# A change to a kernel

A Trainium2 kernel in Tile. Each change is traced through the code before it is run; then its result is given, and at the end why.

## The inputs

From the reference program:

~~~python
D_MODEL = 1024
BATCH = 1
SEQ = 256
DEPTH = 2
DEC_BATCH = 1
DEC_SEQ = 512
PAST_LEN = 128
M_HEADS = 4
M_QK_DIM = 256
M_V_DIM = 256
M_CHUNK = 128
M_IN = 2 * M_HEADS * M_QK_DIM + 2 * M_HEADS * M_V_DIM + 4 * M_HEADS
A_HEADS = 16
A_KV_HEADS = 4
A_GROUP = A_HEADS // A_KV_HEADS
A_HEAD_DIM = 64
WINDOW = 128
A_BLOCK = 128
A_SPAN = A_BLOCK + 2 * WINDOW
A_IN = A_HEADS * A_HEAD_DIM + 2 * A_KV_HEADS * A_HEAD_DIM
NUM_BUCKETS = 32
MAX_DISTANCE = 128
D_FF = 2816
CONV_WIDTH = 3
EPS = 1e-6
N_MIXERS = 2
N_MLSTM_LAYERS = (DEPTH + 1) // 2
N_ATTN_LAYERS = DEPTH // 2
kernel_name = 'hybrid_mlstm_swa_convffn_encoder'
_drawn_inputs = setup_inputs
def setup_inputs(seed: int = 0) -> dict:
    key = jax.random.key(seed)
    ks = jax.random.split(key, 24)
    nrm = lambda k, shape, s: jax.random.normal(k, shape, jnp.float32) * s
    d = D_MODEL
    ig_bias = nrm(ks[6], (N_MLSTM_LAYERS, 2, 1, M_HEADS), 0.1)
    f_bias = 3.0 + 3.0 * jax.random.uniform(ks[7], (N_MLSTM_LAYERS, 2, 1, M_HEADS), jnp.float32)
    b_gate = jnp.concatenate([ig_bias, f_bias], axis=2).reshape(N_MLSTM_LAYERS, 4 * M_HEADS)
    return {
        'x_prompt': nrm(ks[0], (BATCH, SEQ, d), 1.0),
        'x_sample': nrm(ks[1], (DEC_BATCH, DEC_SEQ, d), 1.0),
        'c_prompt': nrm(ks[2], (BATCH, d), 1.0),
        'c_sample': nrm(ks[3], (DEC_BATCH, d), 1.0),
        'adaln_w': nrm(ks[4], (DEPTH, d, 6 * d), 0.5 * d ** -0.5),
        'adaln_b': nrm(ks[5], (DEPTH, 6 * d), 0.02),
        'norm_g': 1.0 + nrm(ks[8], (DEPTH, 2, d), 0.05),
        'mlstm_w_in': nrm(ks[9], (N_MLSTM_LAYERS, d, M_IN), d ** -0.5),
        'mlstm_b_gate': b_gate,
        'mlstm_head_g': 1.0 + nrm(ks[10], (N_MLSTM_LAYERS, M_HEADS, M_V_DIM), 0.05),
        'mlstm_w_out': nrm(ks[11], (N_MLSTM_LAYERS, M_HEADS * M_V_DIM, d), (M_HEADS * M_V_DIM) ** -0.5),
        'attn_w_in': nrm(ks[12], (N_ATTN_LAYERS, d, A_IN), d ** -0.5),
        'attn_sink': nrm(ks[13], (N_ATTN_LAYERS, A_HEADS), 0.5),
        'attn_w_out': nrm(ks[14], (N_ATTN_LAYERS, A_HEADS * A_HEAD_DIM, d), (A_HEADS * A_HEAD_DIM) ** -0.5),
        'rel_bias': nrm(ks[15], (NUM_BUCKETS, A_HEADS), 0.5),
        'ffn_w_up': nrm(ks[16], (DEPTH, d, 2 * D_FF), d ** -0.5),
        'ffn_conv_w': nrm(ks[17], (DEPTH, CONV_WIDTH, 2 * D_FF), CONV_WIDTH ** -0.5),
        'ffn_conv_b': nrm(ks[18], (DEPTH, 2 * D_FF), 0.02),
        'ffn_w_down': nrm(ks[19], (DEPTH, D_FF, d), D_FF ** -0.5),
        'final_g': 1.0 + nrm(ks[20], (d,), 0.05),
    }
def setup_inputs(seed=0):
    import zlib
    import numpy as np
    out = dict(_drawn_inputs(seed))
    spreads = {}
    factors = {'mlstm_head_g': 6.641, 'attn_sink': 40.988, 'rel_bias': 2.807, 'ffn_conv_b': 7.192}
    for name, (base, spread) in spreads.items():
        noise = np.random.default_rng([zlib.crc32(name.encode()), seed]).standard_normal(out[name].shape)
        drawn = base * np.exp(spread * noise) if base else spread * noise
        out[name] = __import__('jax').numpy.asarray(drawn.astype(out[name].dtype))
    for name, factor in factors.items():
        out[name] = (out[name] * factor).astype(out[name].dtype)
    return out
~~~

## The kernel

This version passes the check below. Parts that the changes do not touch are left out, as marked.

~~~python
from contextlib import contextmanager
import numpy as np
import concourse.bacc as bacc
import concourse.bass as bass
import concourse.tile as tile
from concourse import mybir
from concourse.bass_utils import run_bass_kernel_spmd
F32 = mybir.dt.float32
R = mybir.dt.float32r
AF = mybir.ActivationFunctionType
ALU = mybir.AluOpType
P = 128
D = 1024
KC = D // P
T = 768
SEQS = ((256, 768), (0, 256))
SAMPLE, PROMPT = (256, 768, 0), (0, 256, 1)
RANGES = ((256, 512, 0), (512, 768, 0), PROMPT)
H = T // 2
HALVES = ((0, H, None), (H, T, None))
GAP = 4
TG = T + GAP
DEPTH = 2
FF = 2816
FC = FF // P
NPART = FC // 2
EPS = 1e-6
LAG = 3
HELD = float("inf")
BIG = 1.0e30
WINDOW = 128
NG = 0
AB = NG + 32
CW = AB + 96
CB = CW + 264
HG = CB + 88
FG = HG + 8
SK = FG + 8
BG = SK + 16
CT = BG + 2
NCST = CT + 16
ID = 0
MF = ID + P
MB = MF + P
OH = MB + P
NKC = OH + 512
U_MIN = 0
U_MOUT = 16
U_AIN = 20
U_AOUT = 26
U_FFN = 30
N_UNITS = U_FFN + DEPTH * NPART * 3
PAIRED = (0, 4, 1, 5, 2, 6, 3, 7)
def col(t):
    return t + (GAP if t >= 256 else 0)
def pieces(c0, c1):
    return [(max(c0, s0), min(c1, s1), q) for q, (s0, s1) in enumerate(SEQS) if max(c0, s0) < min(c1, s1)]
class Norm:
    def __init__(self, net, xt, rng, apply, pool_adds=True):
        self.net, self.xt, self.rng, self.apply = net, xt, rng, apply
        self.n = rng[1] - rng[0]
        self.sums = []
        self.add = net.nc.gpsimd.tensor_tensor if pool_adds else net.nc.vector.tensor_tensor
    def x(self, c):
        return self.xt[c // 4][:, c % 4, self.rng[0] : self.rng[1]]
    def square(self, c):
        net = self.net
        sq = net.tmp([P, self.n])
        net.nc.scalar.activation(sq, self.x(c), AF.Square)
        self.sums.append(sq)
        if 2 <= len(self.sums) and self.count < KC - 1:
            acc = self.sums[0]
            self.add(acc, acc, self.sums.pop(), ALU.add)
        self.count += 1
    count = 0
    def stages(self):
# ... lines 77 to 83 left out
        r = net.nt.tile([P, nb], F32, tag="nr", name=net.nm("nr"), bufs=3)
# ... lines 85 to 93 left out
    def run(self):
        for c in range(KC):
            self.square(c)
        for _ in self.stages():
            pass
class Net:
    def __init__(self, tc, ctx, io):
        self.tc, self.nc, self.io = tc, tc.nc, io
        pool = lambda n, **k: ctx.enter_context(tc.tile_pool(name=n, bufs=1, **k))
        self.cp = pool("consts")
        self.hp = pool("acts")
        self.stg = pool("stage")
        self.big = pool("big")
        self.nt = pool("normtmp")
# ... lines 108 to 113 left out
    def start(self, rng, gen):
        self.pend.append([next(gen), rng, gen])
    def tick(self, us):
        for p in list(self.pend):
            if p[0] is not HELD:
                p[0] -= us
            if p[0] <= 0:
                p[0] = next(p[2], None)
                if p[0] is None:
                    self.pend.remove(p)
    def advance(self, rng, until=None):
        for p in list(self.pend):
            while p[1] == rng and p[0] != until:
                p[0] = next(p[2], None)
                if p[0] is None:
                    self.pend.remove(p)
                if until is None:
                    break
    def ready(self, rng):
        for p in list(self.pend):
            if p[1][0] < rng[1] and rng[0] < p[1][1]:
                for _ in p[2]:
                    pass
                self.pend.remove(p)
    def nm(self, s):
        self.n += 1
        return f"{s}_{self.n}"
    @contextmanager
    def banks(self, fixed):
        with self.tc.tile_pool(name="ps", bufs=1, space=bass.MemoryType.PSUM) as self.pb:
            self.bank = [self.pb.tile([P, 512], F32, name=self.nm("ps")) for _ in range(4)] if fixed else None
            yield
    def ps(self):
        if self.bank is None:
            return self.pb.tile([P, 512], F32, tag="ps", name=self.nm("ps"), bufs=4)
        self.turn += 1
        return self.bank[self.turn % 4]
    def pa(self):
        return self.psp.tile([P, 512], F32, tag="pa", name=self.nm("pa"), bufs=4)
    def slab(self, shape, dt=F32):
        return self.big.tile(shape, dt, tag="slab", name=self.nm("slab"), bufs=6)
    def tmp(self, shape, dt=F32):
        return self.nt.tile(shape, dt, tag="nt", name=self.nm("nt"), bufs=8)
    def cst(self, col, n=1):
        return self.cstt[:, col : col + n]
    def mm(self, out, lhsT, rhs, start, stop):
        self.nc.tensor.matmul(out, lhsT, rhs, start=start, stop=stop)
    def fp_copy_split(self, hi, lo, src, scale=None):
        nc = self.nc
        if scale is None:
            nc.scalar.copy(hi, src)
            nc.vector.tensor_tensor(lo, src, hi.bitcast(F32), ALU.subtract)
        else:
            nc.scalar.activation(hi, src, AF.Copy, scale=scale)
            nc.vector.scalar_tensor_tensor(lo, src, scale, hi.bitcast(F32), ALU.mult, ALU.subtract)
    def raw(self, src):
        t = self.stg.tile([P, 1024], F32, tag="raw", name=self.nm("raw"), bufs=4)
        self.nc.sync.dma_start(t, src)
        return t
    def load(self, u, h):
        return self.raw(self.io["w"][u, :, h * 1024 : (h + 1) * 1024])
    def split(self, src):
        hi = self.stg.tile([P, 1024], R, tag="whi", name=self.nm("whi"), bufs=3)
        lo = self.stg.tile([P, 1024], R, tag="wlo", name=self.nm("wlo"), bufs=3)
        self.fp_copy_split(hi, lo, src)
        return hi, lo
    def halves(self, u):
        for h in range(2):
            yield h, self.split(self.load(u, h))
    def step(self, gen, n=1):
        for _ in range(n):
            next(gen, None)
    def gemmT(self, w, q, act=None):
        for o in self.gemmT_steps(w, q, act):
            pass
        self.tick((5.2, 2.6)[q])
        return o
    def gemmT_steps(self, w, q, act=None):
        s0, s1 = SEQS[q]
        wh, wl = (t.rearrange("p (k m) -> p k m", k=KC) for t in w)
        ps = self.ps()
        o = ps[:, : s1 - s0]
        for k in range(KC):
            if act is None:
                ah, al = self.hh[:, k, s0:s1], self.hl[:, k, s0:s1]
            else:
                ah, al = act(k, s0, s1)
            self.mm(o, wh[:, k], ah, k == 0, False)
            self.mm(o, wh[:, k], al, False, False)
            self.mm(o, wl[:, k], ah, False, k == KC - 1)
            yield o
    def window(self, items):
        bank = {}
        for rng in RANGES:
            self.ready(rng)
            c0, c1, q = rng
            s0, s1 = SEQS[q]
            for i, (w, consume) in enumerate(items):
                if (i, q) not in bank:
                    bank[i, q] = self.pa() if q else self.ps()
                wh, wl = (t.rearrange("p (k m) -> p k m", k=KC) for t in w)
                o = bank[i, q][:, c0 - s0 : c1 - s0]
                for k in range(KC):
                    ah, al = self.hh[:, k, c0:c1], self.hl[:, k, c0:c1]
                    self.mm(o, wh[:, k], ah, k == 0, False)
                    self.mm(o, wh[:, k], al, False, False)
                    self.mm(o, wl[:, k], ah, False, k == KC - 1)
                self.tick(2.6)
                if c1 == s1:
                    consume(q, bank[i, q][:, : s1 - s0])
    def gemmN(self, u, evac):
        ws = []
        for _, (hi, lo) in self.halves(u):
            ws.append((hi.rearrange("p (k m) -> p k m", k=4), lo.rearrange("p (k m) -> p k m", k=4)))
        for t in range(T // P):
            ps = self.ps()
            o = ps[:, :256]
            for k in range(KC):
                wh, wl = ws[k // 4]
                ah, al = self.hh[:, k, t * P : (t + 1) * P], self.hl[:, k, t * P : (t + 1) * P]
                self.mm(o, ah, wh[:, k % 4], k == 0, False)
                self.mm(o, al, wh[:, k % 4], False, False)
                self.mm(o, ah, wl[:, k % 4], False, k == KC - 1)
            evac(t, o)
    def setup(self):
        nc, io, cp = self.nc, self.io, self.cp
        self.cstt = cp.tile([P, NCST], F32, name="cstt")
        nc.sync.dma_start(self.cstt, io["cst"])
        self.kct = cp.tile([P, 3 * P], F32, name="kct")
        nc.sync.dma_start(self.kct[:, :P], io["kc"][:, :P])
        self.ident = self.kct[:, ID : ID + P]
        self.ones = cp.tile([P, P], F32, name="ones")
        nc.vector.memset(self.ones, 1.0)
        self.inv = cp.tile([P, 2], F32, name="inv")
        nc.vector.memset(self.inv, 1.0 / D)
        self.mhalf = cp.tile([P, 8], F32, name="mhalf")
        nc.vector.memset(self.mhalf, -0.5)
        self.silc = cp.tile([P, KC, 32], F32, name="silc")
        nc.vector.memset(self.silc, 0.0)
        nc.scalar.activation(
            self.silc[:, :, 0:2], self.cst(CT, 16).rearrange("p (k s) -> p k s", s=2), AF.Silu
        )
        self.mod = [cp.tile([P, 48, 2], F32, name=f"mod{l}") for l in range(DEPTH)]
        self.gain = [[cp.tile([P, KC, 2], F32, name=f"gain{l}{i}") for i in range(2)] for l in range(DEPTH)]
        self.ncw = cp.tile([P, 264], F32, name="ncw")
        nc.vector.tensor_scalar(self.ncw, self.cst(CW, 264), -1.0, None, ALU.mult)
        self.zh = self.hp.tile([P, 4, 4, H], R, name="zh")
        self.zl = self.hp.tile([P, 4, 4, H], R, name="zl")
        flat = lambda z: z.rearrange("p a b c -> p (a b c)").rearrange("p (k t) -> p k t", k=KC)
        self.hh, self.hl = flat(self.zh), flat(self.zl)
    def load_x(self, src, ranges=RANGES, xt=None):
        xt = xt or [self.slab([P, 4, T]) for _ in range(2)]
        for c0, c1, _ in ranges:
            for i in range(2):
                self.nc.sync.dma_start(xt[i][:, :, c0:c1], src[:, 4 * i : 4 * i + 4, c0:c1])
        return xt
    def save_x(self, xt, dst, rng):
        c0, c1, _ = rng
        for i in range(2):
            self.nc.sync.dma_start(dst[:, 4 * i : 4 * i + 4, c0:c1], xt[i][:, :, c0:c1])
    def adaln(self, l, th, first=False):
        nc = self.nc
        ps = self.ps()
        hold = None
        for k in range(KC):
            part = []
            for h in range(2):
                c0 = th * 2048 + h * 1024
                src = self.io["adaln_w"][l, k * P : (k + 1) * P, c0 : c0 + 1024]
                if k < 2 or not first:
                    part.append(self.raw(src))
                    continue
                z = (2 * k + h - 4) % 3
                if z == 0:
                    hold = self.slab([P, 3, 1024])
                part.append(hold[:, z])
                nc.sync.dma_start(part[h], src)
            for g in range(4):
                self.mm(
                    ps[32 * g : 32 * g + 32, :],
                    self.silc[:, k, :],
                    part[g // 2][:, (g % 2) * 512 : (g % 2 + 1) * 512],
                    k == 0,
                    k == KC - 1,
                )
            if k < KC - 1:
                yield
        sb = [self.tmp([P, 256]) for _ in range(2)]
        nc.vector.tensor_copy(sb[0], ps[:, :256])
        nc.scalar.copy(sb[1], ps[:, 256:])
        pt = self.ps()
        for b in range(4):
            nc.tensor.transpose(
                pt[:, b * P : (b + 1) * P], sb[b // 2][:, (b % 2) * P : (b % 2 + 1) * P], self.ident
            )
        src = pt.rearrange("p (b g s) -> p g b s", b=4, g=4)[:, :, :, 0:2]
        dst = self.mod[l][:, th * 16 : (th + 1) * 16, :].rearrange("p (g b) s -> p g b s", g=4)
        ab = self.cst(AB + 48 * l + 16 * th, 16).rearrange("p (g b) -> p g b", g=4)
        for s in range(2):
            nc.vector.tensor_tensor(dst[:, :, :, s], src[:, :, :, s], ab, ALU.add)
        i = {0: 0, 2: 1}.get(th)
        if i is not None:
            c0 = 8 if i == 0 else 32
            for s in range(2):
                nc.vector.scalar_tensor_tensor(
                    self.gain[l][i][:, :, s],
                    self.mod[l][:, c0 : c0 + 8, s],
                    1.0,
                    self.cst(NG + (2 * l + i) * 8, 8),
                    ALU.add,
                    ALU.mult,
                )
        yield
    def adaln_v(self, l, pool):
        nc = self.nc
        stt = nc.vector.scalar_tensor_tensor
        rows = [(grp, k) for grp in range(6) for k in range(KC)]
        fetch = lambda grp, k: self.raw(
            self.io["adaln_w"][l, k * P : (k + 1) * P, grp * 1024 : (grp + 1) * 1024]
        )
        raw = fetch(*rows[0])
        yield
        for grp, k in rows:
            if k == 0:
                acc = pool.tile([P, 2, 1024], F32, tag="ada", name=self.nm("ada"), bufs=1)
            row = raw
            if (grp, k) != rows[-1]:
                raw = fetch(*rows[grp * KC + k + 1])
            for s in range(2):
                w = self.silc[:, k, s : s + 1]
                if k == 0:
                    nc.vector.tensor_scalar(acc[:, s], row, w, None, ALU.mult)
                else:
                    stt(acc[:, s], row, w, acc[:, s], ALU.mult, ALU.add)
            if k < KC - 1:
                yield
                continue
            ps = self.ps()
            for s in range(2):
                for b in range(2):
                    r0 = 32 * (2 * s + b)
                    self.mm(ps[r0 : r0 + 32, :], self.ones[:, :32], acc[:, s, b * 512 : (b + 1) * 512], True, True)
            sb = [self.tmp([P, 256]) for _ in range(2)]
            nc.vector.tensor_copy(sb[0], ps[:, :256])
            nc.scalar.copy(sb[1], ps[:, 256:])
            pt = self.ps()
            for t in range(4):
                nc.tensor.transpose(
                    pt[:, t * P : (t + 1) * P], sb[t // 2][:, (t % 2) * P : (t % 2 + 1) * P], self.ident
                )
            src = pt.rearrange("p (t g s) -> p g t s", t=4, g=4)[:, :, :, 0]
            ab = self.cst(AB + 48 * l + 8 * grp, 8).rearrange("p (b t) -> p b t", b=2)
            dst = self.mod[l][:, grp * 8 : (grp + 1) * 8, :].rearrange("p (b t) s -> p b t s", b=2)
            for s in range(2):
                nc.vector.tensor_tensor(dst[:, :, :, s], src[:, 2 * s : 2 * s + 2], ab, ALU.add)
            i = {1: 0, 4: 1}.get(grp)
            if i is not None:
                for s in range(2):
                    stt(
                        self.gain[l][i][:, :, s], self.mod[l][:, grp * 8 : (grp + 1) * 8, s], 1.0,
                        self.cst(NG + (2 * l + i) * 8, 8), ALU.add, ALU.mult,
                    )
            yield
    def modulated(self, l, i):
        nc = self.nc
        def apply(x, pr, rng):
            c0, c1, q = rng
            for c in range(KC):
                t = self.tmp([P, c1 - c0])
                sh = self.mod[l][:, 24 * i + c, q : q + 1]
                nc.vector.scalar_tensor_tensor(t, x(c), self.gain[l][i][:, c, q : q + 1], pr, ALU.mult, ALU.mult)
                hi, lo = self.hh[:, c, c0:c1], self.hl[:, c, c0:c1]
                nc.scalar.activation(hi, t, AF.Identity, bias=sh)
                nc.vector.scalar_tensor_tensor(lo, t, sh, hi.bitcast(F32), ALU.add, ALU.subtract)
            return ()
        return apply
    def scaled(self, x, pr, rng):
        for c in range(KC):
            self.nc.vector.tensor_tensor(x(c), x(c), pr, ALU.mult)
        return ()
    def modulate(self, xt, rng, l, i):
        c0, c1, q = rng
        for c in range(KC):
            x = xt[c // 4][:, c % 4, c0:c1]
            self.nc.gpsimd.tensor_scalar(
                x, x, self.gain[l][i][:, c, q : q + 1], self.mod[l][:, 24 * i + c, q : q + 1], ALU.mult, ALU.add
            )
            self.fp_copy_split(self.hh[:, c, c0:c1], self.hl[:, c, c0:c1], x)
    def output(self, x, pr, rng):
        for c in range(KC):
            t = self.tmp([P, rng[1] - rng[0]])
            self.nc.vector.scalar_tensor_tensor(t, x(c), self.cst(FG + c), pr, ALU.mult, ALU.mult)
            self.nc.sync.dma_start(self.io["y"][:, c, rng[0] : rng[1]], t)
        return ()
    def resid(self, xt, o, l, gc, c, rng):
        c0, c1, q = rng
        x = xt[c // 4][:, c % 4, c0:c1]
        self.nc.vector.scalar_tensor_tensor(x, o, self.mod[l][:, gc + c, q : q + 1], x, ALU.mult, ALU.add)
    def out_proj(self, u0, act, xt, l, apply):
        def tiles():
            kept = []
            for u in range(4):
                for h, w in self.halves(u0 + u):
                    kept.append(w)
                    yield 0, 2 * u + h, w
            for c in (5, 6, 7):
                yield 1, c, kept[c]
            yield 1, 4, self.split(self.load(u0 + 2, 0))
            for u in range(2):
                for h, w in self.halves(u0 + u):
                    yield 1, 2 * u + h, w
        norms = [Norm(self, xt, half, apply) for half in HALVES]
        for i, (z, c, w) in enumerate(tiles()):
            c0, c1, _ = HALVES[z]
            o = self.ps()[:, : c1 - c0]
            self.product(o, w, act, c0, c1)
            self.tick(4.2)
            for p0, p1, q in pieces(c0, c1):
                self.resid(xt, o[:, p0 - c0 : p1 - c0], l, 16, c, (p0, p1, q))
            norms[z].square(c)
            if i % KC == KC - 1:
                self.start(HALVES[z], norms[z].stages())
    def product(self, o, w, act, c0, c1):
        wh, wl = (t.rearrange("p (k m) -> p k m", k=KC) for t in w)
        for k in range(KC):
            if act is None:
                ah, al = self.hh[:, k, c0:c1], self.hl[:, k, c0:c1]
            else:
                ah, al = act(k, c0, c1)
            self.mm(o, wh[:, k], ah, k == 0, False)
            self.mm(o, wh[:, k], al, False, False)
            self.mm(o, wl[:, k], ah, False, k == KC - 1)
    def mlstm(self, pool, gw, xt):
        nc, io = self.nc, self.io
        T6 = T // P
        G = 36
        A = self.slab([P, 4, T])
        B = self.slab([P, 4, T])
        gi, gf, ex, lf = (A[0:G, j] for j in range(4))
        F, a, M, z = (B[0:G, j] for j in range(4))
        nc.vector.memset(B[0:G], 0.0)
        def gates(q, o):
            s0, s1 = SEQS[q]
            nc.scalar.activation(gi[:, s0:s1], o[0:G], AF.Identity, bias=self.cstt[0:G, BG : BG + 1])
            nc.scalar.activation(gf[:, s0:s1], o[64 : 64 + G], AF.Identity, bias=self.cstt[0:G, BG + 1 : BG + 2])
        def keep(t, i, c):
            def evac(q, o):
                s0, s1 = SEQS[q]
                self.fp_copy_split(t[:, 0, c, s0:s1], t[:, 1, c, s0:s1], o, (1.0 / 16.0, None)[i])
            return evac
        qt0 = self.slab([P, 2, 2, T], R)
        ws = [(gw, gates)] + [(w, keep(qt0, 0, c)) for c, w in self.halves(U_MIN)]
        self.load_x(io["x"], RANGES[2:], xt)
        nc.sync.dma_start(self.kct[:, P:], io["kc"][:, P : 3 * P])
        norm = Norm(self, xt, PROMPT, self.modulated(0, 0))
        for c in range(KC):
            norm.square(c)
        self.start(PROMPT, norm.stages())
        self.window(ws)
        self.step(self.fillp, 2)
        self.step(self.fill)
        nc.scalar.preload_act_table_set("natural_log_exp_and_others")
        nc.scalar.activation(ex, gf, AF.Abs)
        nc.scalar.activation(ex, ex, AF.Exp, scale=-1.0)
        nc.scalar.activation(ex, ex, AF.Ln, bias=self.ones[0:G, 0:1])
        nc.vector.tensor_scalar(lf, gf, 0.0, None, ALU.min)
        nc.vector.tensor_tensor(lf, lf, ex, ALU.subtract)
        scan = nc.vector.tensor_tensor_scan
        for s0, s1 in SEQS:
            scan(F[0:4, s0:s1], lf[0:4, s0:s1], z[0:4, s0:s1], 0.0, ALU.add, ALU.add)
            b = slice(s0, s1)
            scan(F[32:36, b][:, ::-1], lf[32:36, b][:, ::-1], z[32:36, b], 0.0, ALU.add, ALU.add)
        nc.vector.tensor_tensor(a, gi, F, ALU.subtract)
        for s0, s1 in SEQS:
            b = slice(s0, s1)
            scan(M[0:4, b], a[0:4, b], z[0:4, b], 0.0, ALU.max, ALU.add)
            scan(M[32:36, b][:, ::-1], a[32:36, b][:, ::-1], z[32:36, b], 0.0, ALU.max, ALU.add)
        md = self.dp.tile([G, T], F32, name="mrows")
        nc.sync.dma_start(md, M)
        aT = pool.tile([P, T6, G], F32, name="aT")
        eT = pool.tile([P, T6, G], F32, name="eT")
        def columns(src, dst):
            pt = self.pa()[:, : T6 * G]
            for t in range(T6):
                nc.tensor.transpose(pt[:, t * G : (t + 1) * G], src[:, t * P : (t + 1) * P], self.ident[0:G, 0:G])
            nc.vector.tensor_copy(dst, pt.rearrange("p (t g) -> p t g", g=G))
        hsT = [self.slab([P, 4, T]) for _ in range(2)]
        for h in range(4):
            mb = self.slab([P, 4, T])
            for d in range(2):
                r = d * 32 + h
                nc.sync.dma_start(mb[:, d], md[r : r + 1, :].to_broadcast([P, T]))
                mask = self.kct[:, (MF, MB)[d] : (MF, MB)[d] + P]
                nc.gpsimd.tensor_tensor(
                    mb[:, 2 + d].rearrange("p (t c) -> p t c", t=T6),
                    mb[:, d].rearrange("p (t c) -> p t c", t=T6),
                    mask.unsqueeze(1).to_broadcast([P, T6, P]),
                    ALU.add,
                )
            qk = []
            for i in range(2):
                if h == 0 and i == 0:
                    qk.append(qt0)
                    continue
                t = self.slab([P, 2, 2, T], R)
                for c, w in self.halves(U_MIN + 3 * h + i):
                    for q in range(2):
                        keep(t, i, c)(q, self.gemmT(w, q))
                        if q <= c:
                            self.step(self.fill)
                qk.append(t)
            qt, kt = qk
            def values():
                v = self.slab([P, 2, T6, 258], R)
                nc.vector.memset(v[:, 0, :, 256:258].bitcast(F32), 1.0)
                nc.vector.memset(v[:, 1, :, 256:258].bitcast(F32), 0.0)
                def evac(t, o):
                    self.fp_copy_split(v[:, 0, t, :256], v[:, 1, t, :256], o)
                    self.step(self.fillp if t % 2 else self.fill, 1 if t < 4 else 0)
                self.gemmN(U_MIN + 3 * h + 2, evac)
                return v
            if h == 0:
                v = values()
                columns(a, aT)
            pts = {}
            for q, (s0, s1) in enumerate(SEQS):
                n = (s1 - s0) // P
                for j in range(n):
                    kj = s0 // P + j
                    ks = slice(kj * P, (kj + 1) * P)
                    S = self.pa()[:, : s1 - s0]
                    for c in range(2):
                        self.mm(S, kt[:, 0, c, ks], qt[:, 0, c, s0:s1], c == 0, False)
                        self.mm(S, kt[:, 0, c, ks], qt[:, 1, c, s0:s1], False, False)
                        self.mm(S, kt[:, 1, c, ks], qt[:, 0, c, s0:s1], False, c == 1)
                    w = (n + 1) * P
                    nb = (j + 1) * P
                    E = pool.tile([P, 640], F32, tag="E", name=self.nm("E"), bufs=2)
                    ab = aT[:, kj, 32 + h : 33 + h]
                    af = aT[:, kj, h : h + 1]
                    act = nc.scalar.activation
                    if j:
                        act(E[:, : j * P], mb[:, 1, s0 : s0 + j * P], AF.Exp, bias=ab, scale=-1.0)
                    act(E[:, j * P : nb], mb[:, 3, ks], AF.Exp, bias=ab, scale=-1.0)
                    act(E[:, nb : nb + P], mb[:, 2, ks], AF.Exp, bias=af, scale=-1.0)
                    if j < n - 1:
                        act(E[:, nb + P : w], mb[:, 0, (kj + 1) * P : s1], AF.Exp, bias=af, scale=-1.0)
                    nc.vector.tensor_tensor(E[:, :nb], S[:, :nb], E[:, :nb], ALU.mult)
                    nc.vector.tensor_tensor(E[:, nb:w], S[:, j * P :], E[:, nb:w], ALU.mult)
                    if q == 0:
                        t = [pool.tile([P, 640], R, tag="PT", name=self.nm("PT"), bufs=8) for _ in range(2)]
                        self.fp_copy_split(t[0][:, :w], t[1][:, :w], E[:, :w])
                        pts[q, j, 0] = [x[:, nb:w] for x in t]
                        pts[q, j, 1] = [x[:, :nb] for x in t]
                    else:
                        for d, cols in ((0, slice(nb, w)), (1, slice(0, nb))):
                            m = cols.stop - cols.start
                            pts[q, j, d] = [self.tmp([P, m], R) for _ in range(2)]
                            self.fp_copy_split(*pts[q, j, d], E[:, cols])
            if h:
                v = values()
            if h == 0:
                nc.vector.tensor_tensor(F, F, M, ALU.add)
                nc.scalar.activation(F, F, AF.Exp, scale=-1.0)
                columns(F, eT)
            ss = pool.tile([P, T6], F32, tag="ss", name=self.nm("ss"), bufs=2)
            for q, (s0, s1) in enumerate(SEQS):
                n = (s1 - s0) // P
                self.step(self.fillp, q)
                hq = []
                for i in range(n):
                    ti = s0 // P + i
                    hs = pool.tile([P, 256], F32, tag="hs", name=self.nm("hs"), bufs=4)
                    hq.append(hs)
                    dn = pool.tile([P, 2], F32, tag="dn", name=self.nm("dn"), bufs=4)
                    out = []
                    for d in range(2):
                        o = self.pa()[:, :258]
                        js = range(0, i + 1) if d == 0 else range(i, n)
                        for j in js:
                            ph, pl = pts[q, j, d]
                            c0 = (i - j) * P if d == 0 else i * P
                            tj = s0 // P + j
                            self.mm(o, ph[:, c0 : c0 + P], v[:, 0, tj], j == js[0], False)
                            self.mm(o, ph[:, c0 : c0 + P], v[:, 1, tj], False, False)
                            self.mm(o, pl[:, c0 : c0 + P], v[:, 0, tj], False, j == js[-1])
                        nc.scalar.activation(dn[:, d : d + 1], o[:, 256:257], AF.Abs)
                        out.append(o)
                    em = eT[:, ti, h:36:32]
                    nc.vector.tensor_tensor(dn, dn, em, ALU.max)
                    nc.vector.reciprocal(dn, dn)
                    nc.scalar.activation(hs, out[0][:, :256], AF.Copy, scale=dn[:, 0:1])
                    nc.vector.scalar_tensor_tensor(hs, out[1][:, :256], dn[:, 1:2], hs, ALU.mult, ALU.add)
                    sq = pool.tile([P, 256], F32, tag="sq", name=self.nm("sq"), bufs=1)
                    nc.scalar.activation(sq, hs, AF.Square, accum_out=ss[:, ti : ti + 1])
                t0, t1 = s0 // P, s1 // P
                nc.vector.tensor_scalar(ss[:, t0:t1], ss[:, t0:t1], 1.0 / 256.0, EPS, ALU.mult, ALU.add)
                nc.gpsimd.tensor_tensor(ss[:, t0:t1], ss[:, t0:t1], self.mhalf[:, : t1 - t0], ALU.pow)
                for ti in range(t0, t1):
                    hs = hq[ti - t0]
                    nc.gpsimd.tensor_scalar(hs, hs, ss[:, ti : ti + 1], 1.0, ALU.mult, ALU.mult)
                for c in range(2):
                    pt = self.pa()
                    for ti in range(t0, t1):
                        nc.tensor.transpose(
                            pt[:, (ti - t0) * P : (ti - t0 + 1) * P], hq[ti - t0][:, c * P : (c + 1) * P], self.ident
                        )
                    ch = 2 * h + c
                    nc.vector.tensor_scalar(
                        hsT[ch // 4][:, ch % 4, s0:s1], pt[:, : s1 - s0], self.cst(HG + ch), None, ALU.mult
                    )
        ho = [self.slab([P, 2, 2, T], R) for _ in range(4)]
        for u in range(4):
            for c, w in self.halves(U_MIN + 12 + u):
                ch = 2 * u + c
                for q, (s0, s1) in enumerate(SEQS):
                    o = self.gemmT(w, q)
                    sg = pool.tile([P, s1 - s0], F32, tag="E", name=self.nm("sg"), bufs=2)
                    nc.scalar.activation(sg, o, AF.Sigmoid)
                    nc.gpsimd.tensor_tensor(sg, sg, hsT[ch // 4][:, ch % 4, s0:s1], ALU.mult)
                    self.fp_copy_split(ho[u][:, 0, c, s0:s1], ho[u][:, 1, c, s0:s1], sg)
                    self.step(self.fill)
        return lambda k, s0, s1: (ho[k // 2][:, 0, k % 2, s0:s1], ho[k // 2][:, 1, k % 2, s0:s1])
    def swa(self, pool):
        nc, io = self.nc, self.io
        oh = pool.tile([33, 512], F32, tag="t", name="oh", bufs=4)
        nc.sync.dma_start(oh, io["kc"][0:33, OH : OH + 512])
        rb = pool.tile([33, 16], F32, name="rb")
        nc.vector.memset(rb[32:33], 1.0)
        nc.sync.dma_start(rb[0:32], io["rel_bias"])
        def halves2(o, hh, ll, p0):
            src = o[p0 : p0 + 64]
            for b in (p0, 64 - p0):
                nc.scalar.copy(hh[b : b + 64], src)
            for b in (p0, 64 - p0):
                nc.vector.tensor_tensor(ll[b : b + 64], src, hh[p0 : p0 + 64].bitcast(F32), ALU.subtract)
        kk = [self.slab([P, 2, 2, T], R) for _ in range(2)]
        def keys(c):
            def evac(q, o):
                s0, s1 = SEQS[q]
                for e in range(2):
                    halves2(o, kk[c][:, e, 0, s0:s1], kk[c][:, e, 1, s0:s1], 64 * e)
            return evac
        qts = [None] * 4
        def queries(u, c):
            if c == 0:
                qts[u] = self.slab([P, 4, T], R)
            qt = qts[u]
            def evac(q, o):
                s0, s1 = SEQS[q]
                for e in range(2):
                    src = o[64 * e : 64 * e + 64]
                    hi = qt[64 * e : 64 * e + 64, 2 * c + e, s0:s1]
                    lo = qt[64 - 64 * e : 128 - 64 * e, 2 * c + e, s0:s1]
                    nc.scalar.activation(hi, src, AF.Copy, scale=0.125)
                    nc.vector.scalar_tensor_tensor(lo, src, 0.125, hi.bitcast(F32), ALU.mult, ALU.subtract)
            return evac
        items = [(w, keys(c)) for c, w in self.halves(U_AIN)]
        rest = self.halves(U_AIN + 2)
        items.append((next(rest)[1], queries(0, 0)))
        self.window(items)
        pb = self.pa()[0:16]
        self.mm(pb, rb, oh, True, True)
        bs = pool.tile([16, 512], F32, tag="t", name="bs", bufs=4)
        nc.scalar.copy(bs, pb)
        bd = self.dp.tile([16, P, 512], F32, name="bdiag")
        nc.sync.dma_start(bd, bs.unsqueeze(1).to_broadcast([16, P, 512]))
        v = pool.tile([P, T // P, 256], F32, name="vn")
        self.gemmN(U_AIN + 1, lambda t, o: nc.scalar.copy(v[:, t], o))
        _, w = next(rest)
        evac = queries(0, 1)
        for q in range(2):
            evac(q, self.gemmT(w, q))
        att = [self.slab([P, 4, T]) for _ in range(2)]
        def project(u):
            for c, w in self.halves(U_AIN + 2 + u):
                evac = queries(u, c)
                for q in range(2):
                    for o in self.gemmT_steps(w, q):
                        yield
                    evac(q, o)
        def pack(c):
            for s0, s1 in SEQS:
                self.fp_copy_split(self.hh[:, c, s0:s1], self.hl[:, c, s0:s1], att[c // 4][:, c % 4, s0:s1])
        class Block:
            pass
        blocks = []
        for j in range(8):
            for q, (s0, s1) in enumerate(SEQS):
                n = (s1 - s0) // P
                for i in range(n):
                    b = Block()
                    b.j, b.q, b.i, b.n, b.s0, b.s1 = j, q, i, n, s0, s1
                    b.lo = max(0, i - 1)
                    b.nk = min(n - 1, i + 1) - b.lo + 1
                    b.K = b.nk * P
                    blocks.append(b)
        bias = {}
        po = {}
        def scores(b):
            j, kv = b.j, b.j // 2
            if j not in bias:
                bias[j] = []
                for e in range(2):
                    bt = pool.tile([P, 384], F32, tag="bt", name=self.nm("bt"), bufs=3)
                    row = bd[2 * j + e]
                    nc.sync.dma_start(
                        bt, bass.AP(tensor=row.tensor, offset=row.offset + 127, ap=[[511, P], [1, 384]])
                    )
                    bias[j].append(bt)
            co = (b.lo - b.i + 1) * P
            k0 = b.s0 + b.lo * P
            q0 = b.s0 + b.i * P
            K = b.K
            b.t = t = pool.tile([P, 2, 384], F32, tag="t", name=self.nm("t"), bufs=4)
            st = pool.tile([P, 8], F32, tag="st", name=self.nm("st"), bufs=6)
            rm, mx, sm, rd = (st[:, 2 * z : 2 * z + 2] for z in range(4))
            for e in range(2):
                S = self.pa()[:, :K]
                qb = qts[j // 2][:, 2 * (j % 2) + e, q0 : q0 + P]
                for z in range(2):
                    self.mm(S, qb, kk[kv // 2][:, kv % 2, z, k0 : k0 + K], z == 0, z == 1)
                nc.vector.tensor_tensor_reduce(
                    out=t[:, e, :K], in0=S, in1=bias[j][e][:, co : co + K], op0=ALU.add, op1=ALU.max,
                    scale=1.0, scalar=-BIG, accum_out=rm[:, e : e + 1],
                )
            sk = self.cst(SK + 2 * j, 2)
            nc.vector.tensor_tensor(mx, rm, sk, ALU.max)
            nc.vector.tensor_tensor(rd, sk, mx, ALU.subtract)
            nc.vector.tensor_scalar(mx, mx, -1.0, None, ALU.mult)
            for e in range(2):
                nc.scalar.activation(
                    t[:, e, :K], t[:, e, :K], AF.Exp, bias=mx[:, e : e + 1], accum_out=sm[:, e : e + 1]
                )
            nc.scalar.activation(rd, rd, AF.Exp)
            nc.vector.tensor_tensor(rd, rd, sm, ALU.add)
            nc.vector.reciprocal(rd, rd)
            for e in range(2):
                nc.gpsimd.tensor_scalar(t[:, e, :K], t[:, e, :K], rd[:, e : e + 1], 1.0, ALU.mult, ALU.mult)
        def flip(b):
            b.pt = pool.tile([P, 2, 384], F32, tag="pt", name=self.nm("pt"), bufs=3)
            for e in range(2):
                pp = self.pa()[:, : b.K]
                for kb in range(b.nk):
                    ks = slice(kb * P, (kb + 1) * P)
                    nc.tensor.transpose(pp[:, ks], b.t[:, e, ks], self.ident)
                if e:
                    nc.vector.tensor_copy(b.pt[:, e, : b.K], pp)
                else:
                    nc.scalar.copy(b.pt[:, e, : b.K], pp)
# ... lines 764 to 803 left out
    def quarter(self, i):
        y = lambda z: z.rearrange("p j k t -> p (j k) t")
        if i < 2:
            return [[y(z)[:, 4 * i + k] for k in range(4)] for z in (self.yh, self.yl)]
        if i < 6:
            return [[y(z)[:, 4 * i - 8 + k] for k in range(4)] for z in (self.zh, self.zl)]
        return self.b22
    def combined(self, l, i, pool):
        nc = self.nc
        one = lambda dt: pool.tile([P, H], dt, tag="bq", name=self.nm("bq"), bufs=8)
        full = {}
        def put(j, k, src):
            hi, lo = self.quarter(j)
            self.fp_copy_split(hi[k], lo[k], src)
        def modulate(b, c, x, pr, rng):
            c0, c1, _ = rng
            for p0, p1, q in pieces(c0, c1):
                s = slice(p0 - c0, p1 - c0)
                sh = self.mod[l][:, 24 * i + c, q : q + 1]
                nc.vector.scalar_tensor_tensor(
                    b[:, s], x(c)[:, s], self.gain[l][i][:, c, q : q + 1], pr[:, s], ALU.mult, ALU.mult
                )
                nc.scalar.activation(b[:, s], b[:, s], AF.Identity, bias=sh)
        def apply(x, pr, rng):
# ... lines 828 to 838 left out
            yield HELD
            n2 = [self.tmp([P, H]) for _ in range(4)]
            for k in range(4):
                b22 = held[:, 4 + k]
# ... lines 843 to 858 left out
    def quarters(self, o, w, j, start):
        hi, lo = self.quarter(j)
        wh, wl = (t.rearrange("p (k m) -> p k m", k=4) for t in w)
        mm = self.nc.tensor.matmul
        for k in range(4):
            mm(o, wh[:, k], hi[k], start=start and k == 0, stop=False, skip_group_check=True)
            mm(o, wh[:, k], lo[k], start=False, stop=False, skip_group_check=True)
            mm(o, wl[:, k], hi[k], start=False, stop=k == 3, skip_group_check=True)
        self.tick(2.1)
    def pair(self, pool, u, bank, rows, early=False, spare=False, pool_adds=True):
# ... lines 869 to 875 left out
        else:
            s1 = pool.tile([P, 512], F32, tag="s1", name=self.nm("s1"), bufs=1)
# ... lines 878 to 882 left out
        if not spare:
            s1h = pool.tile([P, 512], R, tag="s1h", name=self.nm("s1h"), bufs=1)
            s1l = pool.tile([P, 512], R, tag="s1l", name=self.nm("s1l"), bufs=1)
        yield
        part = lambda w, i: [t[:, 512 * i : 512 * (i + 1)] for t in w]
        def evict(r, o):
            for p0, p1, _ in pieces(0, H):
                nc.scalar.copy(r[:, col(p0) : col(p0) + p1 - p0], o[:, p0:p1])
# ... lines 891 to 893 left out
        if early:
            fork = self.tmp([P, H])
            nc.scalar.copy(fork, a)
            self.quarters(a, part(wa, 1), self.B21, False)
# ... lines 898 to 909 left out
        self.quarters(e, (s1h, s1l), self.N1, True)
        p5 = self.tmp([P, H])
        nc.scalar.copy(p5, e)
        yield
# ... lines 914 to 927 left out
        self.quarters(d, part(wb, 0), self.T3, False)
        u3 = self.tmp([P, H])
        nc.scalar.copy(u3, d)
        yield
# ... lines 932 to 942 left out
        def conv(u, y, ch, sign):
            cw, cb = (self.cstt, self.ncw)[sign], self.cst(CB + l * 44 + ch)
            w = lambda tap: cw[:, CW * (1 - sign) + (l * 44 + ch) * 3 + tap :][:, :1]
            nc.scalar.activation(y, u, AF.Identity, bias=cb, scale=w(1))
            stt = nc.vector.scalar_tensor_tensor
            stt(y[:, 1:], u[:, :-1], w(0), y[:, 1:], ALU.mult, ALU.add)
            stt(y[:, :-1], u[:, 1:], w(2), y[:, :-1], ALU.mult, ALU.add)
# ... lines 950 to 985 left out
        def mark(t):
            hi, _ = self.quarter(self.B11)
            self.mm(t, hi[0][:, :P], hi[0], True, True)
        def marked(i):
            t = self.pa()[:, :H]
            if i > 1:
                mark(t)
            return t
# ... lines 994 to 1022 left out
    def run(self):
        tc = self.tc
        self.setup()
        with self.banks(False), tc.tile_pool(name="mlstm", bufs=1) as pool:
            act = self.first(pool)
        xs = self.dp.tile([P, KC, T], F32, name="xs")
        for l in range(DEPTH):
            if l == 1:
                with self.banks(False), tc.tile_pool(name="swa", bufs=1) as pool:
                    act = self.swa(pool)
            with self.banks(True), tc.tile_pool(name="ffn", bufs=1) as pool:
                self.yh = pool.tile([P, 2, 4, H], R, name="yh")
                self.yl = pool.tile([P, 2, 4, H], R, name="yl")
# ... lines 1036 to 1040 left out
    def first(self, pool):
# ... lines 1042 to 1049 left out
        Norm(self, xt, RANGES[1], self.scaled).run()
        self.graw = self.raw(self.io["wg"])
        steps(2)
        gates = self.split(self.graw)
        for rng in RANGES[:2]:
            self.modulate(xt, rng, 0, 0)
        def chain(*gens):
            for g in gens:
                yield from g
        self.fillp = chain(self.adaln(0, 1), self.adaln(0, 2))
        self.fill = self.adaln_v(1, pool)
        act = self.mlstm(pool, gates, xt)
        for _ in chain(self.fillp, self.fill):
            pass
        return act
def _colpack(a):
    a = a.reshape(a.shape[:-1] + (-1, P))
    return np.moveaxis(a, -1, 0).reshape(P, -1)
def _unit_T(w):
    return w.reshape(KC, P, 2, P).transpose(1, 2, 0, 3).reshape(P, 2048)
def _unit_N(w):
    return w.reshape(KC, P, 256).transpose(1, 0, 2).reshape(P, 2048)
def _unit_D(w):
    return w.reshape(2, P, D).transpose(1, 0, 2).reshape(P, 2048)
def _buckets():
    out = np.zeros(511, np.int64)
    edges = [8, 12, 16, 23, 32, 46, 64, 91]
    for i in range(511):
        rel = i - 255
        n = abs(rel)
        b = n if n < 8 else 7 + sum(n >= e for e in edges)
        out[i] = b + (16 if rel > 0 else 0)
    return out
def _shape_constants():
    kc = np.zeros((P, NKC), np.float32)
    kc[:, ID : ID + P] = np.eye(P, dtype=np.float32)
    s = np.arange(P)[:, None]
    t = np.arange(P)[None, :]
    kc[:, MF : MF + P] = np.where(s > t, BIG, 0.0)
    kc[:, MB : MB + P] = np.where(s < t, BIG, 0.0)
    b = _buckets()
    kc[b, OH + np.arange(511)] = 1.0
    rel = np.arange(511) - 255
    kc[32, OH : OH + 511] = np.where(np.abs(rel) > WINDOW, -BIG, 0.0)
    return kc
# ... lines 1095 to 1146 left out
def build(arr):
    from contextlib import ExitStack
    nc = bacc.Bacc("TRN2", target_bir_lowering=False, num_devices=1, dynamic_dma_scratch_size=1024)
    io = {
        n: nc.dram_tensor(f"in_{n}_dram", a.shape, mybir.dt.from_np(a.dtype), kind="ExternalInput").ap()
        for n, a in arr.items()
    }
    io["y"] = nc.dram_tensor("out_0_dram", (P, KC, T), F32, kind="ExternalOutput").ap()
    with tile.TileContext(nc, schedule_with_timeline_sim=True) as tc, ExitStack() as ctx:
        Net(tc, ctx, io).run()
    return nc
def kernel(**inputs):
    arr = _pack({n: np.asarray(a) for n, a in inputs.items()})
    nc = build(arr)
    r = run_bass_kernel_spmd(nc, [{f"in_{n}_dram": a for n, a in arr.items()}], core_ids=[0])
    y = r.results[0]["out_0_dram"].transpose(1, 0, 2).reshape(D, T).T
    return (
        np.ascontiguousarray(y[0:256]).reshape(1, 256, D),
        np.ascontiguousarray(y[256:768]).reshape(1, 512, D),
    )
~~~

## The check

Each version is built for the chip and then run in the instruction-level simulator with its race detector on. The run must end, and the outputs must be finite and agree with the reference within bounds. A version can fail by a data race, a semaphore race, a deadlock, NaN or inf, wrong values, a read of memory that it has not written, or a refusal by the build. The simulator fills memory that was never written with NaN and refuses most reads of bytes that still belong to an earlier tile. Tile gives a tile its slot at its first write; tiles of one tag take their slots in the order in which the code first writes them, while other ready work may be reordered; a deadlock over slots is found when the kernel is built.

## Change 1, to the kernel above

~~~diff
--- before.py
+++ after.py
@@ -298,7 +298,8 @@
                 )
             if k < KC - 1:
                 yield
-        sb = [self.tmp([P, 256]) for _ in range(2)]
+        sb = self.stg.tile([P, 2, 256], F32, tag="raw", name=self.nm("sb"), bufs=4)
+        sb = [sb[:, z] for z in range(2)]
         nc.vector.tensor_copy(sb[0], ps[:, :256])
         nc.scalar.copy(sb[1], ps[:, 256:])
         pt = self.ps()
@@ -353,7 +354,8 @@
                 for b in range(2):
                     r0 = 32 * (2 * s + b)
                     self.mm(ps[r0 : r0 + 32, :], self.ones[:, :32], acc[:, s, b * 512 : (b + 1) * 512], True, True)
-            sb = [self.tmp([P, 256]) for _ in range(2)]
+            sb = self.stg.tile([P, 2, 256], F32, tag="raw", name=self.nm("sb"), bufs=4)
+            sb = [sb[:, z] for z in range(2)]
             nc.vector.tensor_copy(sb[0], ps[:, :256])
             nc.scalar.copy(sb[1], ps[:, 256:])
             pt = self.ps()
@@ -579,7 +581,7 @@
             ss = pool.tile([P, T6], F32, tag="ss", name=self.nm("ss"), bufs=2)
             for q, (s0, s1) in enumerate(SEQS):
                 n = (s1 - s0) // P
-                self.step(self.fillp, q)
+                self.step(self.fillp)
                 hq = []
                 for i in range(n):
                     ti = s0 // P + i
~~~

### Trace

1. The hunks in order.
 - Hunk 1 (`adaln`): two `tmp` tiles (tag "nt", 8 slots) become one [P, 2, 256] F32 tile of tag "raw" in `stg` (4 slots), cut into `sb[:, 0]` and `sb[:, 1]`.
 - Hunk 2 (`adaln_v`): the same replacement.
 - Hunk 3 (`mlstm`): `self.step(self.fillp, q)` becomes `self.step(self.fillp)`, so one step is taken at q=0 as well as at q=1.

2. Shapes and space. The new tile holds 2*256*4 = 2048 bytes per partition. The raw tile is 1024*4 = 4096, and slots are sized to the largest, so `stage` does not grow. The "nt" tag loses only small users.

3. Name and view check. `sb = [sb[:, z] for z in range(2)]` evaluates with the old tile bound, then rebinds. Each view is [P, 256]. `nc.vector.tensor_copy(sb[0], ps[:, :256])` and `nc.scalar.copy(sb[1], ps[:, 256:])` fill all 512 columns. Transposes read `sb[b // 2][:, (b % 2) * P : ...]`, i.e. 0:128 and 128:256 of each half. Every byte read is written first, and the F32 input and identity are as before.

4. Does sharing one tile between a VectorE and a ScalarE writer create a race? The column ranges are disjoint, and Tile derives the ordering from accesses. Both read the same PSUM bank, which the Trainium skill's PSUM page says must not be simultaneous for two engines. Those reads are of the same `ps` tile as before, and Tile serializes same-bank pairs of two engines within a tile. It closes.

5. Can tag "raw" deadlock with four slots? Count tiles whose last use lies later in the code at each request.
 - `adaln`, th 1 or 2: two raws per k, both read by `self.mm` before the yield, so none is carried across it. At k=7 both reads precede `sb`.
 - `adaln_v`: one prefetched `raw` crosses each yield. At k=7 of group 0, `row` has been consumed by both `stt` calls, the prefetch for group 1 is live, and `sb` is second. At the last row there is no prefetch, and `raw` aliases the consumed row.
 - `halves`: `self.split(self.load(u, h))` consumes its raw immediately.
 Worst case among these is the `adaln_v` prefetch plus two `adaln` parts, three of four; with `sb` it is two. A request thus waits only on instructions earlier in the code.

6. Does `graw` add to that in `first`? `self.graw = self.raw(...)`, `steps(2)`, then `self.split(self.graw)`. The definition of `steps` is left out. If it ends an `adaln`, the visible live set is `graw`, two parts or `sb`: at most three. No visible line exceeds four.

7. Does `sb` wait on something behind it? Its release needs four PE transposes into `pt = self.ps()`. Live "ps" banks at that moment are the adaln accumulator and `pt`, two of four; during `gemmN` evac, `o` has been read before the step. `adaln_v` can finish a group while `adaln` holds its accumulator: three banks live. The `window` banks are consumed before fillp first steps. It closes.

8. Hunk 3 by counting. Each `adaln` takes 8 nexts, so `fillp` holds 16. The sequence after the change: 2 after the window, `values` adds 2 (t=1, 3) giving 4, and q=0 and q=1 give 6. Head 1: values reaches 8, finishing th=1 inside evac at t=3; then 10. Head 2: 12, 14. Head 3: values reaches 16, and the last two steps hit `next(gen, None)`. Nothing raises.

9. Does earlier completion overwrite anything in use? th=1 writes `mod[0][:, 16:32]` and th=2 writes `mod[0][:, 32:48]` and `gain[0][1]`. Printed layer-0 norm work in `mlstm` reads `modulated(0, 0)`: shifts 0..7 and `gain[0][0]`, disjoint. The residual gate 16+c is read in `out_proj`, after `first` drains both chains.

10. Does the q=0 step meet a full "nt" tag? The q=1 scores create 2*2*2 = 8 `self.tmp` tiles, all live at that step. A finishing `adaln` would formerly have asked for two more; now it asks for "raw", so this dependence is gone. The q=0 steps are numbers 5, 9, 13 and a spent one: they take only raws and, at step 9, a fresh "ps" bank while the previous accumulator is dead.

11. A later DMA raw into the slot `sb` left must follow the PE transposes; that release comes from Tile's tracking of all accessors of the tile, including both views.

12. Forecast: the riskiest new access is `sb` in tag "raw" beside the `adaln_v` prefetch, closed by `row` being spent in `stt(acc[:, s], row, ...)` before it, with at most three of four slots live. No fault was found; the hidden body of `first` leaves a small remainder.

Verdict before the run: it passes the check (chance of passing: 91 in 100).

### Result

The version passed the check. It also gave the right result on a Trainium2 chip.

## Why change 1 passed

A near version deadlocked:

~~~text
DeadlockException: Deadlock detected!
Tile E_353_2483 (needed by I-2484, InstActivation from kernel.py::556) is waiting for a slot of tag 'E' of pool 'mlstm' (bufs=2); all of that tag's slots are held by E_345_2448, E_349_2465.
Tile nt_265_1888 (needed by I-1890, InstTensorCopy from kernel.py::302) is waiting for a slot of tag 'nt' of pool 'normtmp' (bufs=8); all of that tag's slots are held by nt_238_1712, nt_239_1713, nt_240_1716, nt_241_1717, nt_244_1733, nt_245_1734, nt_246_1737, nt_247_1738.
[cut]
~~~

From that version to this one:

~~~diff
--- before.py
+++ after.py
@@ -299,5 +299,6 @@
             if k < KC - 1:
                 yield
-        sb = [self.tmp([P, 256]) for _ in range(2)]
+        sb = self.stg.tile([P, 2, 256], F32, tag="raw", name=self.nm("sb"), bufs=4)
+        sb = [sb[:, z] for z in range(2)]
         nc.vector.tensor_copy(sb[0], ps[:, :256])
         nc.scalar.copy(sb[1], ps[:, 256:])
@@ -354,5 +355,6 @@
                     r0 = 32 * (2 * s + b)
                     self.mm(ps[r0 : r0 + 32, :], self.ones[:, :32], acc[:, s, b * 512 : (b + 1) * 512], True, True)
-            sb = [self.tmp([P, 256]) for _ in range(2)]
+            sb = self.stg.tile([P, 2, 256], F32, tag="raw", name=self.nm("sb"), bufs=4)
+            sb = [sb[:, z] for z in range(2)]
             nc.vector.tensor_copy(sb[0], ps[:, :256])
             nc.scalar.copy(sb[1], ps[:, 256:])
~~~

The riskiest place is the end of an `adaln` inside `values` of head 1. With `self.step(self.fillp)` at both q, its steps are 2 after the window, 4 after head 0's values, 6 after its two q steps, and 8 at t=3 of head 1's values. All eight "nt" slots then hold the q=1 `pts` (2 j × 2 d × 2).

The near version asks "nt" there. Its message shows this: `nt_265`, for the `InstTensorCopy`, waits on `nt_238` to `nt_247`. The likely rest of the cycle, from the code: those slots are freed by the q=1 products. Their `pa` tiles follow the q=0 ones, which need `v` for t=4 and t=5. Those `ps` tiles follow `pt`, which waits for `sb`. The stalled `E_353` is likely a consequence.

Here `sb` is in "raw", whose occupants are spent by work that needs no `pts`, so `pt` and the later tiles go on. The deciding rule is first writes in code order within a tag (stated under "The check") together with slot counts from the code. Before the change step 8 fell at q=1, after `values` had ended, so the wait for the q=1 products was harmless. The same count puts `adaln_v`'s group ends outside `values`, so its move likely was not needed; that variant is not run.

The trace in hindsight. Steps 5 and 8 carried the forecast: at most three of four "raw" slots, and th=1 "finishing th=1 inside evac at t=3". Recounted for `adaln`, `adaln_v` and `halves`, both hold. Step 10 noticed eight live "nt" tiles but asked only about the q=0 steps; the dangerous ends are steps 8 and 16, inside the values of heads 1 and 3, so the order cycle was never drawn. Step 6, and step 9's "after `first` drains both chains" as to where `out_proj` is called, lean partly on left-out lines; the pass settles the slot doubt of step 6 for this build.

To carry over. When interleaved background work is advanced earlier, recount at which call it reaches its temporary tiles, and check whether the slots there are held by tiles whose readers depend, through first-write order of other tags, on tiles requested after it.
